# A change to a kernel

A Trainium2 kernel in Tile. Each change is traced through the code before it is run; then its result is given, and at the end why.

## The inputs

From the reference program:

~~~python
D_MODEL = 1024
BATCH = 1
SEQ = 256
DEPTH = 2
N_MIXERS = 2
EPS = 1e-6
D_FF = 2816
POOL_WINDOWS = (2, 4, 8, 16)
N_POOL_GROUPS = 4
POOL_GROUP = D_MODEL // N_POOL_GROUPS
N_HEADS = 16
HEAD_DIM = D_MODEL // N_HEADS
N_KV_GROUPS = 4
HEADS_PER_GROUP = N_HEADS // N_KV_GROUPS
ROPE_DIM = HEAD_DIM // 4
ROPE_THETA = 500000.0
CMP_BLOCK = 32
CMP_STRIDE = 16
CMP_HIDDEN = 256
SEL_BLOCK = 64
N_SELECT = 8
SEL_Q_BLOCK = 32
WINDOW = 256
WIN_Q_BLOCK = 128
Q_WIDTH = N_HEADS * HEAD_DIM
KV_WIDTH = N_KV_GROUPS * HEAD_DIM
GATE_WIDTH = 3 * N_HEADS
IN_WIDTH = Q_WIDTH + 6 * KV_WIDTH + GATE_WIDTH
SPLIT_POINTS = tuple(Q_WIDTH + i * KV_WIDTH for i in range(7))
N_POOL_LAYERS = (DEPTH + N_MIXERS - 1) // N_MIXERS
N_NSA_LAYERS = DEPTH // N_MIXERS
NEG_INF = -1e30
kernel_name = "hybrid_pool_nsa_macaron"
_drawn_inputs = setup_inputs
def setup_inputs(seed: int = 0) -> dict:
    key = jax.random.key(seed)
    ks = jax.random.split(key, 20)
    nrm = lambda k, shape, fan_in: jax.random.normal(k, shape, jnp.float32) * (fan_in ** -0.5)
    return {
        "x": jax.random.normal(ks[0], (BATCH, SEQ, D_MODEL), jnp.float32),
        "norm_gains": 1.0 + 0.05 * jax.random.normal(ks[1], (DEPTH, 6, D_MODEL), jnp.float32),
        "ffn_w_gate": nrm(ks[2], (DEPTH, 2, D_MODEL, D_FF), D_MODEL),
        "ffn_w_up": nrm(ks[3], (DEPTH, 2, D_MODEL, D_FF), D_MODEL),
        "ffn_w_down": nrm(ks[4], (DEPTH, 2, D_FF, D_MODEL), D_FF),
        "pool_w": nrm(ks[5], (N_POOL_LAYERS, N_POOL_GROUPS, POOL_GROUP, POOL_GROUP), POOL_GROUP),
        "pool_b": 0.01 * jax.random.normal(ks[6], (N_POOL_LAYERS, N_POOL_GROUPS, POOL_GROUP), jnp.float32),
        "pool_scale": 0.5 + 0.1 * jax.random.normal(ks[7], (N_POOL_LAYERS, D_MODEL), jnp.float32),
        "nsa_w_in": nrm(ks[8], (N_NSA_LAYERS, D_MODEL, IN_WIDTH), D_MODEL),
        "nsa_cmp_pos_k": 0.1 * jax.random.normal(ks[9], (N_NSA_LAYERS, CMP_BLOCK, HEAD_DIM), jnp.float32),
        "nsa_cmp_pos_v": 0.1 * jax.random.normal(ks[10], (N_NSA_LAYERS, CMP_BLOCK, HEAD_DIM), jnp.float32),
        "nsa_cmp_wk1": nrm(ks[11], (N_NSA_LAYERS, CMP_BLOCK * HEAD_DIM, CMP_HIDDEN), CMP_BLOCK * HEAD_DIM),
        "nsa_cmp_wk2": nrm(ks[12], (N_NSA_LAYERS, CMP_HIDDEN, HEAD_DIM), CMP_HIDDEN),
        "nsa_cmp_wv1": nrm(ks[13], (N_NSA_LAYERS, CMP_BLOCK * HEAD_DIM, CMP_HIDDEN), CMP_BLOCK * HEAD_DIM),
        "nsa_cmp_wv2": nrm(ks[14], (N_NSA_LAYERS, CMP_HIDDEN, HEAD_DIM), CMP_HIDDEN),
        "nsa_w_o": nrm(ks[15], (N_NSA_LAYERS, Q_WIDTH, D_MODEL), Q_WIDTH),
    }
def setup_inputs(seed=0):
    import zlib
    import numpy as np
    out = dict(_drawn_inputs(seed))
    spreads = {}
    factors = {'nsa_cmp_pos_k': 5.817}
    for name, (base, spread) in spreads.items():
        noise = np.random.default_rng([zlib.crc32(name.encode()), seed]).standard_normal(out[name].shape)
        drawn = base * np.exp(spread * noise) if base else spread * noise
        out[name] = __import__('jax').numpy.asarray(drawn.astype(out[name].dtype))
    for name, factor in factors.items():
        out[name] = (out[name] * factor).astype(out[name].dtype)
    return out
~~~

## The kernel

This version passes the check below. Parts that the changes do not touch are left out, as marked.

~~~python
from contextlib import ExitStack
import numpy as np
import concourse.bass as bass
import concourse.tile as tile
from concourse import mybir
from concourse._compat import with_exitstack
F32 = mybir.dt.float32
F32R = mybir.dt.float32r
BF16 = mybir.dt.bfloat16
AF = mybir.ActivationFunctionType
OP = mybir.AluOpType
AX = mybir.AxisListType
PSUM = bass.MemoryType.PSUM
P = 128
S = 256
NT = S // P
DM = 1024
KD = DM // P
FF = 2816
EPS = 1e-6
WINDOWS = (2, 4, 8, 16)
NH, HD, NG, NR = 16, 64, 4, 4
# ... lines 23 to 31 stand in the diff
    q = np.arange(P)
    c["amask"] = np.where(q[None, :] <= q[:, None], 0.0, NEG).astype(np.float32)
    pos = np.arange(S)
    end = np.arange(16) * 16 + 31
    cm = np.where((end[None, :] <= pos[:, None]) & (np.arange(16)[None, :] < NCMP), 0.0, NEG)
    c["cmask"] = np.ascontiguousarray(cm.reshape(NT, P, 16).transpose(1, 0, 2).reshape(P, NT * 16)).astype(np.float32)
    c["anyv"] = np.ascontiguousarray((pos >= 31).reshape(NT, P).T).astype(np.float32)
    inv = (np.float32(1) / (np.float32(THETA) ** (np.arange(0, ROPE, 2, dtype=np.float32) / np.float32(ROPE)))).astype(np.float32)
    ang = pos.astype(np.float32)[:, None] * inv[None, :]
    cs = np.concatenate([np.cos(ang), np.sin(ang)], axis=1).astype(np.float32)
    c["rope"] = np.ascontiguousarray(cs.reshape(NT, P, ROPE).transpose(1, 0, 2).reshape(P, NT * ROPE))
# ... lines 43 to 56 stand in the diff
    return np.concatenate([a[:, :, n0:n0 + n].reshape(P, k * n) for n0, n in chunks], axis=1)
def _rows(w):
    k = w.shape[0] // P
    return np.ascontiguousarray(w.reshape(k, P, w.shape[1]).transpose(1, 0, 2).reshape(P, k * w.shape[1]))
def _layout(x, norm_gains, ffn_w_gate, ffn_w_up, ffn_w_down, pool_w, pool_b, pool_scale,
            nsa_w_in, nsa_cmp_pos_k, nsa_cmp_pos_v, nsa_cmp_wk1, nsa_cmp_wk2,
            nsa_cmp_wv1, nsa_cmp_wv2, nsa_w_o):
    a = {}
    a["x"] = np.ascontiguousarray(x.reshape(S, DM))
# ... lines 66 to 73 stand in the diff
    w = nsa_w_in[0]
    sl = lambda i: w[:, 1024 + 256 * i:1280 + 256 * i]
    gt = w[:, 2560:2608]
    w = np.concatenate([sl(0), gt[:, :24], sl(1), gt[:, 24:], sl(2), sl(4), w[:, :512], sl(3), sl(5), w[:, 512:1024]], axis=1)
    a["win"] = _chunked(w, IN_CHUNKS)
    a["posk"] = np.ascontiguousarray(nsa_cmp_pos_k[0].reshape(16, P).T)
    a["posv"] = np.ascontiguousarray(nsa_cmp_pos_v[0].reshape(16, P).T)
    a["wk1"] = _rows(nsa_cmp_wk1[0])
    a["wv1"] = _rows(nsa_cmp_wv1[0])
    k2 = nsa_cmp_wk2[0].reshape(2, P, 64).transpose(1, 0, 2)
# ... lines 84 to 101 stand in the diff
    ident, amask = csm[:, 0:128], csm[:, 128:256]
    cmask = csm[:, 256:288].rearrange("p (t n) -> p t n", t=NT)
# ... lines 104 to 150 stand in the diff
        r = pp.tile([P, 1], F32, name="rs", bufs=4)
# ... lines 152 to 317 stand in the diff
            for q in V:
                nc.vector.memset(q[:, :, :, 0::2, :].bitcast(F32), 0.0)
            pos = np_.tile([P, 2, 2, 8], F32, name="pos")
            nc.sync.dma_start(pos[:, 0], d["posk"].rearrange("p (a b) -> p a b", a=2))
            nc.sync.dma_start(pos[:, 1], d["posv"].rearrange("p (a b) -> p a b", a=2))
            wk2 = np_.tile([P, 2, P], F32, name="wk2")
# ... lines 324 to 356 stand in the diff
                s_ = rope[:, t, None, 8:16].to_broadcast([P, 2 * n, 8])
                A = np_.tile([P, n, 2, 8], F32, name="rA", bufs=1)
                B = np_.tile([P, n, 2, 8], F32, name="rB", bufs=1)
                w = np_.tile([P, n, 2, 8], F32, name="rV", bufs=1)
                nc.vector.tensor_copy(w, v)
                wf = w.rearrange("p h a b -> p (h a) b")
                nc.vector.tensor_mul(A.rearrange("p h a b -> p (h a) b"), wf, c_)
# ... lines 364 to 373 stand in the diff
                nc.scalar.activation(kd, kr.rearrange("p (h e) -> p h e", h=8)[:, :, None, :].to_broadcast([P, 8, 2, HD]), AF.Copy)
                for br in range(2):
                    pt = psG.tile([P, NG, P], F32, name="g")
# ... lines 377 to 382 stand in the diff
                ph = psG.tile([P, 512], F32, name="g")
                for ab in range(2):
                    w1 = raw_piece(d[("wk1", "wv1")[kv]][:, ab * 2048:(ab + 1) * 2048]).rearrange("p (l n) -> p l n", l=8)
                    for l in range(8):
                        nc.tensor.matmul(ph[:64, :256], Z[kv][:, ab, l].rearrange("p g n -> p (g n)"), w1[:, l, :],
                                         start=ab == 0 and l == 0, stop=ab == 1 and l == 7)
                e = np_.tile([64, 256], F32, name="he", bufs=1)
                nc.scalar.activation(e, ph[:64, :256], AF.Exp, scale=-1.0)
                nc.vector.tensor_scalar(e, e, 1.0, None, op0=OP.add)
                nc.vector.reciprocal(e, e)
                hid = np_.tile([64, 256], F32, name="hid", bufs=1)
                nc.vector.tensor_mul(hid, e, ph[:64, :256])
                pt = psG.tile([P, 2, 64], F32, name="g")
                for c in range(2):
                    nc.tensor.transpose(pt[:, c, :], hid[:, c * P:(c + 1) * P], ident[:64, :64])
                nc.vector.tensor_copy(hidT[:, kv, :, :, :15], pt.rearrange("p c (g n) -> p c g n", g=NG)[:, :, :, :15])
            kbd = np_.tile([P, NG, 2, 16], F32, name="kbd")
            nc.vector.memset(kbd, 0.0)
            pk = psG.tile([P, NG, 16], F32, name="g")
# ... lines 402 to 407 left out
            for c in range(2):
                vb = np_.tile([P, 8, HD], F32, name=f"VB{c}")
                pv = psG.tile([P, HD], F32, name="g")
                rep = np_.tile([P, 2, 2, NR, 16], F32, name="rep", bufs=1)
                for k in range(2):
                    nc.vector.tensor_copy(rep[:, k], hidT[:, 1, k, 2 * c:2 * c + 2, None, :].to_broadcast([P, 2, NR, 16]))
                for k in range(2):
                    nc.tensor.matmul(pv, rep[:, k].rearrange("p a b c -> p (a b c)"), wv2[:, k, :],
                                     start=k == 0, stop=k == 1)
                nc.vector.tensor_mul(vb, pv[:, None, :].to_broadcast([P, 8, HD]), bmask[:, :, None].to_broadcast([P, 8, HD]))
                VB.append(vb)
            qT = {}
            PcT = {}
# ... lines 421 to 432 stand in the diff
                    for k in range(4):
                        nc.tensor.transpose(pt[:, k, :], qs[:, k * P:(k + 1) * P], ident)
                    q = tuple(np_.tile([P, 4, P], F32R, name=f"q{'hl'[i]}{c}{t}") for i in range(2))
                    split(q, pt)
                    qT[c, t] = q
                    sc = psG.tile([P, 8, 16], F32, name="g")
                    for k in range(4):
                        nc.tensor.matmul(sc[:, 2 * k:2 * k + 2, :].rearrange("p a b -> p (a b)"), qn[:, k, :],
                                         kbd[:, 2 * c + k // 2].rearrange("p a b -> p (a b)"), start=True, stop=True)
                    e = np_.tile([P, 8, 16], F32, name="ce", bufs=2)
                    bc = lambda v: v[:, :, None].to_broadcast([P, 8, 16])
                    nc.vector.tensor_add(e, sc, cmask[:, t, None, :].to_broadcast([P, 8, 16]))
                    st = np_.tile([P, 2, 8], F32, name="cst", bufs=2)
                    nc.vector.tensor_reduce(st[:, 0], e, axis=AX.X, op=OP.max)
                    nc.vector.tensor_sub(e, e, bc(st[:, 0]))
                    nc.scalar.activation(e, e, AF.Exp)
                    nc.vector.tensor_reduce(st[:, 1], e, axis=AX.X, op=OP.add)
                    nc.vector.reciprocal(st[:, 1], st[:, 1])
                    nc.vector.tensor_mul(st[:, 1], st[:, 1], gates[t][:, 8 * c:8 * c + 8])
                    nc.vector.tensor_mul(e, e, bc(st[:, 1]))
                    pt = psG.tile([P, P], F32, name="g")
                    nc.tensor.transpose(pt, e.rearrange("p a b -> p (a b)"), ident)
                    pc = np_.tile([P, P], F32, name=f"PcT{c}{t}")
                    nc.vector.tensor_copy(pc, pt)
                    PcT[c, t] = pc
            OT = [None, None]
            def unit(t, g):
# ... lines 460 to 464 left out
                st = np_.tile([P, 2, 8], F32, name="ast", bufs=2)
                for pr in range(2):
                    sp = psA.tile([P, DM], F32, name="acc")
                    sv = sp.rearrange("p (h c) -> p h c", h=2)[:, :, :2 * nk].rearrange("p h (b k) -> p h b k", b=2)
                    pk_ = 2 * (g % 2) + pr
                    for par in range(2):
                        rs = slice(par * 64, (par + 1) * 64)
                        o = sv[:, par]
                        A = [v[rs, pk_, :] for v in q]
                        B = [v[rs, g, :, :nk] for v in kT]
# ... lines 475 to 479 left out
                    pe = np_.tile([P, 4, S], F32, name="big", bufs=3)
                    for a in range(4):
                        i = pr * 4 + a
                        nc.scalar.activation(pe[:, a, :nk], sv[:, a // 2, a % 2, :], AF.Exp, bias=st[:, 0, i:i + 1], accum_out=st[:, 1, i:i + 1])
                    Ps.append(pe)
                r = np_.tile([P, 8], F32, name="ar", bufs=2)
                nc.vector.reciprocal(r, st[:, 1])
                for br in range(2):
                    nc.vector.tensor_mul(r[:, br::2], r[:, br::2], gates[t][:, 16 + br * 16 + 4 * g:16 + br * 16 + 4 * g + 4])
                for pr in range(2):
                    nc.gpsimd.tensor_tensor(Ps[pr][:, :, :nk], Ps[pr][:, :, :nk],
                                            r[:, pr * 4:pr * 4 + 4, None].to_broadcast([P, 4, nk]), op=OP.mult)
                o = psG.tile([P, 2, P], F32, name="g")
                for pr in range(2):
                    nc.tensor.matmul(o[:, pr, :], VB[c][:, 4 * (g % 2) + 2 * pr:4 * (g % 2) + 2 * pr + 2, :].rearrange("p a b -> p (a b)"),
                                     PcT[c, t], start=pr == 0, stop=False, skip_group_check=True)
                nblk = 2 * (t + 1)
                n = 0
                for br in range(2):
                    for kt in range(t + 1):
                        pt = psG.tile([P, 2, 2, P], F32, name="g")
                        for pr in range(2):
                            for par in range(2):
                                nc.tensor.transpose(pt[:, par, pr, :], Ps[pr][:, par * 2 + br, kt * P:(kt + 1) * P], ident)
                        hl = tuple(np_.tile([P, 2, 2, P], F32R, name=f"PT{'hl'[i]}", bufs=2) for i in range(2))
                        split(hl, pt)
                        n += 1
                        for par in range(2):
                            A = [v[:, kt, br, 2 * g + 1 - par:2 * g + 3 - par, :].rearrange("p a b -> p (a b)") for v in V]
                            B = [v[:, par] for v in hl]
                            last = n == nblk and par == 1
                            nc.tensor.matmul(o, A[0], B[0], start=False, stop=False, skip_group_check=True)
# ... lines 512 to 550 stand in the diff
    nsa(gain(8), 9)
    ffn(1, 1, gain(10), 11, last=True)
def kernel(**inputs):
    import concourse.bacc as bacc
    from concourse.bass_utils import run_bass_kernel_spmd
    arrays = _layout(**{k: np.asarray(v) for k, v in inputs.items()})
    nc = bacc.Bacc("TRN2", target_bir_lowering=False, num_devices=1)
# ... lines 558 to 564 stand in the diff
~~~

## The check

Each version is built for the chip and then run in the instruction-level simulator with its race detector on. The run must end, and the outputs must be finite and agree with the reference within bounds. A version can fail by a data race, a semaphore race, a deadlock, NaN or inf, wrong values, a read of memory that it has not written, or a refusal by the build. The simulator fills memory that was never written with NaN and refuses most reads of bytes that still belong to an earlier tile. Tile gives a tile its slot at its first write; tiles of one tag take their slots in the order in which the code first writes them, while other ready work may be reordered; a deadlock over slots is found when the kernel is built.

## Change 1, to the kernel above

~~~diff
--- before.py
+++ after.py
@@ -23,9 +23,11 @@
 ROPE = 16
 THETA = 500000.0
 NCMP = 15
-CHUNKS = [(0, 512), (512, 512), (1024, 512), (1536, 512), (2048, 512), (2560, 256)]
+NU = FF // 256
+UNITS = [(u * 256, 256) for u in range(NU)]
 IN_CHUNKS = [(0, 280), (280, 280), (560, 512), (1072, 512), (1584, 512), (2096, 512)]
 NEG = -1e30
+TC = dict(schedule_with_timeline_sim=True)
 def _const_arrays():
     c = {}
     c["ident"] = np.eye(P, dtype=np.float32)
@@ -43,14 +45,16 @@
     c["bmask"] = (np.arange(P)[:, None] // 16 == np.arange(8)[None, :]).astype(np.float32)
     small = np.concatenate([c[k] for k in ("ident", "amask", "cmask", "anyv", "rope", "bmask")], axis=1)
     band = np.zeros((4, S, S), np.float32)
-    inv_cnt = np.zeros((4, S), np.float32)
+    icnt = np.zeros((P, 4, NT), np.float32)
     for g, w in enumerate(WINDOWS):
         cnt = np.minimum(pos + 1, w)
         d = pos[None, :] - pos[:, None]
         band[g] = ((d >= 0) & (d < w)).astype(np.float32) - np.eye(S, dtype=np.float32) * cnt[None, :]
-        inv_cnt[g] = np.float32(1) / cnt.astype(np.float32)
-    band = np.ascontiguousarray(band.reshape(4, NT, P, S).transpose(2, 0, 1, 3).reshape(P, 4 * NT * S))
-    return np.ascontiguousarray(small), band, inv_cnt.reshape(1, 4 * S)
+        icnt[:, g, :] = (np.float32(1) / cnt.astype(np.float32)).reshape(NT, P).T
+    band = np.stack([band[:, :P, :P], band[:, :P, P:], band[:, P:, P:]], axis=1)
+    band = np.ascontiguousarray(band.transpose(2, 0, 1, 3).reshape(P, 12 * P))
+    small = np.concatenate([small, icnt.reshape(P, 4 * NT)], axis=1)
+    return np.ascontiguousarray(small), band
 def _chunked(w, chunks):
     k = w.shape[0] // P
     a = w.reshape(k, P, w.shape[1]).transpose(1, 0, 2)
@@ -66,8 +70,8 @@
     a["gains"] = np.ascontiguousarray(norm_gains.reshape(12, DM))
     for i in range(2):
         for j in range(2):
-            a[f"wg{i}{j}"] = _chunked(ffn_w_gate[i, j], CHUNKS)
-            a[f"wu{i}{j}"] = _chunked(ffn_w_up[i, j], CHUNKS)
+            a[f"wg{i}{j}"] = _chunked(ffn_w_gate[i, j], UNITS)
+            a[f"wu{i}{j}"] = _chunked(ffn_w_up[i, j], UNITS)
             a[f"wd{i}{j}"] = _rows(ffn_w_down[i, j])
     a["pw"] = np.ascontiguousarray(pool_w[0].reshape(4, 2, P, 256).transpose(2, 0, 1, 3).reshape(P, 2048))
     a["pbs"] = np.ascontiguousarray(np.concatenate([pool_b[0].reshape(1, DM), pool_scale[0].reshape(1, DM)], axis=0))
@@ -84,18 +88,17 @@
     a["wk2"] = np.ascontiguousarray(np.concatenate([k2, k2], axis=2).reshape(P, 256))
     a["wv2"] = _rows(nsa_cmp_wv2[0])
     a["wo"] = _rows(nsa_w_o[0])
-    a["c_small"], a["c_band"], a["c_icnt"] = _const_arrays()
+    a["c_small"], a["c_band"] = _const_arrays()
     return a
 @with_exitstack
 def _trunk(ctx: ExitStack, tc: tile.TileContext, d, out):
     nc = tc.nc
     pp = ctx.enter_context(tc.tile_pool(name="pp", bufs=1))
-    wp = ctx.enter_context(tc.tile_pool(name="wp", bufs=1))
+    wp = ctx.enter_context(tc.tile_pool(name="wp", bufs=3))
     psA = ctx.enter_context(tc.tile_pool(name="psA", bufs=2, space=PSUM))
     psG = ctx.enter_context(tc.tile_pool(name="psG", bufs=4, space=PSUM))
     x = [pp.tile([P, DM], F32, name=f"x{t}") for t in range(NT)]
-    for t in range(NT):
-        nc.sync.dma_start(x[t], d["x"][t * P:(t + 1) * P, :])
+    nc.sync.dma_start(x[0], d["x"][0:P, :])
     NSM = d["c_small"].shape[1]
     csm = pp.tile([P, NSM], F32, name="csm")
     nc.sync.dma_start(csm, d["c_small"])
@@ -104,47 +107,46 @@
     anyv = csm[:, 288:290]
     rope = csm[:, 290:322].rearrange("p (t n) -> p t n", t=NT)
     bmask = csm[:, 322:330]
+    icnt = csm[:, 330:338].rearrange("p (g t) -> p g t", g=4)
     neghalf = pp.tile([P, 1], F32, name="neghalf")
     nc.vector.memset(neghalf, -0.5)
     def gain(n):
         g = pp.tile([P, DM], F32, name="gain", bufs=2)
         nc.sync.dma_start(g, d["gains"][n:n + 1, :].to_broadcast([P, DM]))
         return g
-    wpool2 = [None]
-    cnt = [0]
-    def slot(n):
-        k = cnt[0]
-        cnt[0] += 1
-        if wpool2[0] is not None and k % 7 >= 3:
-            return wpool2[0]
-        return wp
+    H = [slice(h * 512, (h + 1) * 512) for h in range(2)]
     def raw_piece(src):
         n = src.shape[1]
-        r = wp.tile([P, 2048], F32, name="raw", bufs=2)
+        r = pp.tile([P, 2048], F32, name="raw", bufs=2)
         nc.sync.dma_start(r[:, :n], src)
         return r[:, :n]
-    def piece(src):
+    def piece(src, pool=None, tag="w", bufs=3, step=2048):
         n = src.shape[1]
         r = raw_piece(src)
-        pool = slot(n)
-        b = 3 if pool is wp else 4
-        hi = pool.tile([P, 2048], F32R, name="whi", bufs=b)
-        lo = pool.tile([P, 2048], F32R, name="wlo", bufs=b)
-        nc.scalar.activation(hi[:, :n], r, AF.Copy)
-        nc.vector.tensor_tensor(lo[:, :n], r, hi[:, :n].bitcast(F32), op=OP.subtract)
+        pool = pool or wp
+        hi = pool.tile([P, 2048], F32R, name=tag + "hi", bufs=bufs)
+        lo = pool.tile([P, 2048], F32R, name=tag + "lo", bufs=bufs)
+        for a in range(0, n, step):
+            b = min(n, a + step)
+            nc.scalar.activation(hi[:, a:b], r[:, a:b], AF.Copy)
+            nc.vector.tensor_tensor(lo[:, a:b], r[:, a:b], hi[:, a:b].bitcast(F32), op=OP.subtract)
         return hi[:, :n], lo[:, :n]
-    def view(pr, pat, **kw):
-        return tuple(v.rearrange(pat, **kw) for v in pr)
+    def ksplit(pr, k):
+        v = [q.rearrange("p (k n) -> p k n", k=k) for q in pr]
+        return [(v[0][:, i, :], v[1][:, i, :]) for i in range(k)]
     def mm3(o, A, B, start, stop):
         nc.tensor.matmul(o, A[0], B[0], start=start, stop=False)
         nc.tensor.matmul(o, A[0], B[1], start=False, stop=False)
         nc.tensor.matmul(o, A[1], B[0], start=False, stop=stop)
+    def split(dst, src):
+        nc.scalar.activation(dst[0], src, AF.Copy)
+        nc.vector.tensor_tensor(dst[1], src, dst[0].bitcast(F32), op=OP.subtract)
     def rstd(src, half):
         s = pp.tile([P, 2], F32, name="ssq", bufs=4)
         k = 4.0 if half else 1.0
         for h in range(2):
-            j = pp.tile([P, 512], BF16, name="junk", bufs=2)
-            nc.scalar.activation(j, src[:, h * 512:(h + 1) * 512], AF.Square,
+            j = pp.tile([P, 512], BF16, name="junk", bufs=1)
+            nc.scalar.activation(j, src[:, H[h]], AF.Square,
                                  scale=(2.0 if half else 1.0) / 32.0, accum_out=s[:, h:h + 1])
         v = pp.tile([P, 1], F32, name="ms", bufs=4)
         nc.vector.tensor_scalar(v, s[:, 0:1], s[:, 1:2], EPS * k, op0=OP.add, op1=OP.add)
@@ -152,166 +154,175 @@
         nc.gpsimd.tensor_tensor(r, v, neghalf, op=OP.pow)
         return r
     def post(t, f, g, half, last=False):
+        fg = pp.tile([P, DM], F32, name="fx", bufs=2)
+        for h in range(2):
+            nc.vector.tensor_mul(fg[:, H[h]], f[:, H[h]], g[:, H[h]])
         r = rstd(f, half)
         for h in range(2):
-            sl = slice(h * 512, (h + 1) * 512)
-            y = pp.tile([P, 512], F32, name="y", bufs=3)
-            nc.vector.scalar_tensor_tensor(y, f[:, sl], r, g[:, sl], op0=OP.mult, op1=OP.mult)
-            nc.vector.tensor_add(x[t][:, sl], x[t][:, sl], y)
+            nc.vector.scalar_tensor_tensor(x[t][:, H[h]], fg[:, H[h]], r, x[t][:, H[h]], op0=OP.mult, op1=OP.add)
             if last:
-                nc.sync.dma_start(out[t * P:(t + 1) * P, sl], x[t][:, sl])
-    def norm(t, g):
-        r = rstd(x[t], False)
-        xn = pp.tile([P, DM], F32, name="xn", bufs=1)
-        for h in range(2):
-            sl = slice(h * 512, (h + 1) * 512)
-            nc.vector.scalar_tensor_tensor(xn[:, sl], x[t][:, sl], r, g[:, sl], op0=OP.mult, op1=OP.mult)
-        return xn
-    def split(dst, src):
-        nc.scalar.activation(dst[0], src, AF.Copy)
-        nc.vector.tensor_tensor(dst[1], src, dst[0].bitcast(F32), op=OP.subtract)
-    def xT_tiles(t):
-        return tuple(pp.tile([P, KD, P], F32R, name=f"xT{'hl'[i]}{t}") for i in range(2))
-    def normT(t, g):
-        xn = norm(t, g)
-        xT = xT_tiles(t)
+                nc.sync.dma_start(out[t * P:(t + 1) * P, H[h]], x[t][:, H[h]])
+    def scaled(t, g):
+        xg = pp.tile([P, DM], F32, name="fx", bufs=2)
+        nc.gpsimd.tensor_tensor(xg[:, H[0]], x[t][:, H[0]], g[:, H[0]], op=OP.mult)
+        nc.vector.tensor_mul(xg[:, H[1]], x[t][:, H[1]], g[:, H[1]])
+        return xg
+    def transposeT(src, dst):
         for h in range(2):
             pt = psG.tile([P, 4, P], F32, name="g")
             for k in range(4):
-                nc.tensor.transpose(pt[:, k, :], xn[:, (4 * h + k) * P:(4 * h + k + 1) * P], ident)
-            split([xT[i][:, 4 * h:4 * h + 4, :] for i in range(2)], pt)
-        return xT
-    def ffn(i, j, g_pre, g_post, last=False):
+                nc.tensor.transpose(pt[:, k, :], src[:, (4 * h + k) * P:(4 * h + k + 1) * P], ident)
+            split([q[:, 4 * h:4 * h + 4, :] for q in dst], pt)
+    def normT(t, g, xT):
+        xg = scaled(t, g)
+        r = rstd(x[t], False)
+        for h in range(2):
+            nc.vector.tensor_scalar(xg[:, H[h]], xg[:, H[h]], r, None, op0=OP.mult)
+        transposeT(xg, [q[:, :, t * P:(t + 1) * P] for q in xT])
+    def xT_tiles():
+        return tuple(pp.tile([P, KD, S], F32R, name=f"xT{i}") for i in "hl")
+    def ffn(i, j, g_pre, g_post, last=False, first=False):
         wg, wu, wd = d[f"wg{i}{j}"], d[f"wu{i}{j}"], d[f"wd{i}{j}"]
-        with tc.tile_pool(name="fp", bufs=2) as fp:
-            wpool2[0] = fp
-            xT = [normT(t, g_pre) for t in range(NT)]
+        with tc.tile_pool(name="fp", bufs=2, reuse_waits="tile") as fp:
+            cnt = [0]
+            def load(w, u, fine=False):
+                c = cnt[0] % 4
+                cnt[0] += 1
+                src = w[:, u * 2048:(u + 1) * 2048]
+                pr = piece(src, step=1024 if fine else 2048) if c < 3 else piece(src, fp, "x", 1, 1024 if fine else 2048)
+                return ksplit(pr, 8)
+            xT = xT_tiles()
+            normT(0, g_pre, xT)
+            G = [load(wg, 0, True)]
+            if first:
+                nc.sync.dma_start(x[1], d["x"][P:S, :])
+            normT(1, g_pre, xT)
+            G.append(load(wg, 1, True))
+            U = [load(wu, u, True) for u in range(2)]
             gp = gain(g_post)
             acc = [psA.tile([P, DM], F32, name="acc") for t in range(NT)]
-            def up(w, n0, n):
-                base = 8 * n0
-                if n == 512:
-                    ps = [view(piece(w[:, base + h * 2048:base + (h + 1) * 2048]), "p (k n) -> p k n", k=4) for h in range(2)]
-                    return [(q[0][:, k, :], q[1][:, k, :]) for q in ps for k in range(4)]
-                q = view(piece(w[:, base:base + 8 * n]), "p (k n) -> p k n", k=8)
-                return [(q[0][:, k, :], q[1][:, k, :]) for k in range(8)]
-            def down_pieces(n0, n):
-                b0 = n0 // P
-                r = []
-                for b in range(0, n // P, 2):
-                    q = view(piece(wd[:, (b0 + b) * DM:(b0 + b + 2) * DM]), "p (k n) -> p k n", k=2)
-                    r += [(q[0][:, k, :], q[1][:, k, :]) for k in range(2)]
-                return r
-            def down(t, c, hT, W):
-                nb = CHUNKS[c][1] // P
-                for b in range(nb):
-                    A = (hT[0][:, b, :], hT[1][:, b, :])
-                    for h in range(2):
-                        sl = slice(h * 512, (h + 1) * 512)
-                        mm3(acc[t][:, sl], A, (W[b][0][:, sl], W[b][1][:, sl]),
-                            c == 0 and b == 0, c == len(CHUNKS) - 1 and b == nb - 1)
-            hTs, Ws = {}, {}
-            for c, (n0, n) in enumerate(CHUNKS):
-                G = up(wg, n0, n)
-                U = up(wu, n0, n)
-                pg = {}
-                order = [(0, 0), (0, 1), (1, 0), (1, 1)] if c == 0 else [(0, 0), (1, 0), (0, 1), (1, 1)]
-                for t, w in order:
-                    pg[t, w] = psG.tile([P, 512], F32, name="g")
-                    B = (G, U)[w]
-                    for k in range(KD):
-                        mm3(pg[t, w][:, :n], (xT[t][0][:, k, :], xT[t][1][:, k, :]), B[k], k == 0, k == KD - 1)
-                Ws[c] = down_pieces(n0, n)
+            A = lambda t, k: [q[:, k, t * P:(t + 1) * P] for q in xT]
+            hT, WD = {}, {}
+            def gated(pg, pu):
+                sg = fp.tile([P, 512], F32, name="sg", bufs=2)
+                nc.scalar.activation(sg, pg, AF.Silu)
+                nc.vector.tensor_mul(sg, sg, pu)
+                return sg
+            def down(t, us, half_outer=False):
+                its = [(u, b, h) for u in us for b in range(2) for h in range(2)]
+                if half_outer:
+                    its.sort(key=lambda q: q[2])
+                for u, b, h in its:
+                    L = [q[:, b, t * P:(t + 1) * P] for q in hT[u]]
+                    mm3(acc[t][:, H[h]], L, [q[:, H[h]] for q in WD[u][b]],
+                        u == 0 and b == 0, u == NU - 1 and b == 1)
+            def load_down(u):
+                WD[u] = ksplit(piece(wd[:, u * 2048:(u + 1) * 2048], fp, "d", 3), 2)
+            pf = {}
+            for t in range(NT):
+                for w, B in enumerate((G, U)):
+                    o = psG.tile([P, 512], F32, name="g")
+                    pf[t, w] = o
+                    for u in range(2):
+                        for k in range(KD):
+                            mm3(o[:, u * 256:(u + 1) * 256], A(t, k), B[u][k], k == 0, k == KD - 1)
+            h01 = tuple(fp.tile([P, 4, S], F32R, name=f"h01{q}", bufs=1) for q in "hl")
+            for t in range(NT):
+                h = gated(pf[t, 0], pf[t, 1])
+                pt = psG.tile([P, 4, P], F32, name="g")
+                for b in range(4):
+                    nc.tensor.transpose(pt[:, b, :], h[:, b * P:(b + 1) * P], ident)
+                split([q[:, :, t * P:(t + 1) * P] for q in h01], pt)
+            for u in range(2):
+                hT[u] = [q[:, 2 * u:2 * u + 2, :] for q in h01]
+                load_down(u)
+            LAG = 3
+            todo = {0: 0, 1: 0}
+            for u in range(2, NU):
+                W = (load(wg, u), load(wu, u))
+                ps = []
+                for w in range(2):
+                    o = psG.tile([P, 2, S], F32, name="g")
+                    ps.append(o)
+                    for b in range(2):
+                        for k in range(KD):
+                            L = [q[:, b * P:(b + 1) * P] for q in W[w][k]]
+                            mm3(o[:, b, :], L, [q[:, k, :] for q in xT], k == 0, k == KD - 1)
+                h = gated(*[o.rearrange("p a b -> p (a b)") for o in ps])
+                q = tuple(fp.tile([P, 2, S], F32R, name=f"hT{q}", bufs=5) for q in "hl")
+                split([v.rearrange("p a b -> p (a b)") for v in q], h)
+                hT[u] = q
+                load_down(u)
                 for t in range(NT):
-                    sg = fp.tile([P, 512], F32, name="sg")
-                    nc.scalar.activation(sg[:, :n], pg[t, 0][:, :n], AF.Silu)
-                    h = fp.tile([P, 512], F32, name="h")
-                    nc.vector.tensor_mul(h[:, :n], sg[:, :n], pg[t, 1][:, :n])
-                    pt = psG.tile([P, 4, P], F32, name="g")
-                    for b in range(n // P):
-                        nc.tensor.transpose(pt[:, b, :], h[:, b * P:(b + 1) * P], ident)
-                    hT = tuple(fp.tile([P, 4, P], F32R, name=f"hT{'hl'[q]}{t}") for q in range(2))
-                    split([q[:, :n // P, :] for q in hT], pt[:, :n // P, :])
-                    hTs[c, t] = hT
-                if c and c < len(CHUNKS) - 1:
-                    for t in range(NT):
-                        down(t, c - 1, hTs[c - 1, t], Ws[c - 1])
-            L = len(CHUNKS) - 1
-            for t in range(NT):
-                for c in (L - 1, L):
-                    down(t, c, hTs[c, t], Ws[c])
-            for t in range(NT):
+                    upto = u - 1 if t == 0 else min(u - 1, NU - 1 - LAG)
+                    n = 2 if u == 2 else 1
+                    us = [v for v in range(todo[t], upto + 1)]
+                    if us:
+                        down(t, us)
+                        todo[t] = us[-1] + 1
+            for t in range(NT):
+                down(t, list(range(todo[t], NU)), True)
                 post(t, acc[t], gp, True, last)
-            wpool2[0] = None
     def pool_mixer(g_pre, g_post):
-        with tc.tile_pool(name="mp", bufs=1) as mp:
-            bandf = mp.tile([P, 2048], F32, name="bandf")
-            nc.sync.dma_start(bandf, d["c_band"])
-            band = mp.tile([P, 4, NT, S], F32R, name="band")
-            nc.vector.tensor_copy(band.rearrange("p a b c -> p (a b c)"), bandf)
-            icnt = mp.tile([P, 4, S], F32, name="icnt")
-            nc.sync.dma_start(icnt.rearrange("p a b -> p (a b)"), d["c_icnt"].to_broadcast([P, 4 * S]))
+        with tc.tile_pool(name="mp", bufs=1, reuse_waits="tile") as mp:
+            band = mp.tile([P, 4, 3, P], F32R, name="band")
+            nc.scalar.activation(band.rearrange("p a b c -> p (a b c)"), raw_piece(d["c_band"]), AF.Copy)
             pbs = mp.tile([P, 2, DM], F32, name="pbs")
             for q in range(2):
                 nc.sync.dma_start(pbs[:, q, :], d["pbs"][q:q + 1, :].to_broadcast([P, DM]))
-            W = view(piece(d["pw"]), "p (g k n) -> p g k n", g=4, k=2)
+            W = ksplit(piece(d["pw"], step=1024), 8)
             gp = gain(g_post)
-            hh = []
-            for t in range(NT):
-                xn = norm(t, g_pre)
-                hl = tuple(mp.tile([P, DM], F32R, name=f"h{'hl'[q]}{t}") for q in range(2))
-                for h in range(2):
-                    split([q[:, h * 512:(h + 1) * 512] for q in hl], xn[:, h * 512:(h + 1) * 512])
-                hh.append(hl)
-            dT = []
-            for g in range(4):
-                pt = psG.tile([P, 2, S], F32, name="g")
-                for k in range(2):
-                    ch = (2 * g + k) * P
-                    n = 0
-                    for t in range(NT):
-                        for q in range(2):
-                            nc.tensor.matmul(pt[:, k, :], hh[t][q][:, ch:ch + P], band[:, g, t, :], start=n == 0, stop=n == 3)
-                            n += 1
-                df = mp.tile([P, 2, S], F32, name="df", bufs=2)
-                nc.vector.tensor_mul(df, pt, icnt[:, g:g + 1, :].to_broadcast([P, 2, S]))
-                hl = tuple(mp.tile([P, 2, S], F32R, name=f"d{'hl'[q]}", bufs=4) for q in range(2))
-                split(hl, df)
-                dT.append(hl)
-            for t in range(NT):
+            ys = []
+            for t in range(NT):
+                xg = scaled(t, g_pre)
+                r = rstd(x[t], False)
+                xT = tuple(mp.tile([P, KD, P], F32R, name=f"px{q}{t}") for q in "hl")
+                transposeT(xg, xT)
                 acc = psA.tile([P, DM], F32, name="acc")
                 for g in range(4):
                     for k in range(2):
-                        mm3(acc[:, g * 256:(g + 1) * 256], [q[:, k, t * P:(t + 1) * P] for q in dT[g]],
-                            (W[0][:, g, k, :], W[1][:, g, k, :]), k == 0, k == 1)
-                m = mp.tile([P, DM], F32, name="m", bufs=2)
+                        mm3(acc[:, g * 256:(g + 1) * 256], [q[:, 2 * g + k, :] for q in xT], W[2 * g + k], k == 0, k == 1)
+                y = tuple(mp.tile([P, DM], F32R, name=f"py{q}{t}") for q in "hl")
                 for h in range(2):
-                    sl = slice(h * 512, (h + 1) * 512)
-                    nc.vector.tensor_add(m[:, sl], acc[:, sl], pbs[:, 0, sl])
-                    nc.vector.tensor_mul(m[:, sl], m[:, sl], pbs[:, 1, sl])
+                    nc.scalar.activation(y[0][:, H[h]], acc[:, H[h]], AF.Copy, scale=r)
+                    nc.vector.scalar_tensor_tensor(y[1][:, H[h]], acc[:, H[h]], r, y[0][:, H[h]].bitcast(F32),
+                                                   op0=OP.mult, op1=OP.subtract)
+                ys.append(y)
+                o = psA.tile([P, DM], F32, name="acc")
+                for g in range(4):
+                    sl = slice(g * 256, (g + 1) * 256)
+                    its = [(b, q) for b in range(t + 1) for q in range(2)]
+                    for n, (b, q) in enumerate(its):
+                        nc.tensor.matmul(o[:, sl], band[:, g, t + b, :], ys[b][q][:, sl], start=n == 0, stop=n == len(its) - 1)
+                m = mp.tile([P, DM], F32, name=f"m{t}")
+                for g in range(4):
+                    sl = slice(g * 256, (g + 1) * 256)
+                    nc.vector.scalar_tensor_tensor(m[:, sl], o[:, sl], icnt[:, g, t:t + 1], pbs[:, 0, sl], op0=OP.mult, op1=OP.add)
+                for h in range(2):
+                    nc.vector.tensor_mul(m[:, H[h]], m[:, H[h]], pbs[:, 1, H[h]])
                 post(t, m, gp, False)
     def nsa(g_pre, g_post):
-        with tc.tile_pool(name="np", bufs=1) as np_:
-            xT = [normT(t, g_pre) for t in range(NT)]
-            gp = gain(g_post)
+        with tc.tile_pool(name="np", bufs=1, reuse_waits="tile") as np_:
             identr = np_.tile([P, P], F32R, name="identr")
             nc.vector.tensor_copy(identr, ident)
             amaskr = np_.tile([P, P], F32R, name="amaskr")
             nc.vector.tensor_copy(amaskr, amask)
             win = d["win"]
-            def in_pieces(c):
+            def in_pieces(c, step=2048):
                 n0, n = IN_CHUNKS[c]
-                r = []
-                for h in range(2):
-                    q = view(piece(win[:, 8 * n0 + 4 * h * n:8 * n0 + 4 * (h + 1) * n]), "p (k n) -> p k n", k=4)
-                    r += [(q[0][:, k, :], q[1][:, k, :]) for k in range(4)]
-                return r
+                o = 8 * n0
+                return [v for h in range(2) for v in ksplit(piece(win[:, o + 4 * h * n:o + 4 * (h + 1) * n], step=step), 4)]
             def proj(c, W, t):
                 n = IN_CHUNKS[c][1]
                 o = psG.tile([P, 512], F32, name="g")
                 for k in range(KD):
-                    mm3(o[:, :n], (xT[t][0][:, k, :], xT[t][1][:, k, :]), W[k], k == 0, k == KD - 1)
+                    mm3(o[:, :n], [q[:, k, t * P:(t + 1) * P] for q in xT], W[k], k == 0, k == KD - 1)
                 return o
+            xT = xT_tiles()
+            normT(0, g_pre, xT)
+            W2 = in_pieces(2, 1024)
+            normT(1, g_pre, xT)
+            gp = gain(g_post)
             gates = [np_.tile([P, 48], F32, name=f"gates{t}") for t in range(NT)]
             kT = tuple(np_.tile([P, NG, 2, S], F32R, name=f"kT{q}") for q in "hl")
             V = tuple(np_.tile([P, NT, 2, 9, HD], F32R, name=f"V{q}") for q in "hl")
@@ -324,33 +335,6 @@
             nc.sync.dma_start(wk2, d["wk2"].rearrange("p (a b) -> p a b", a=2))
             wv2 = np_.tile([P, 2, HD], F32, name="wv2")
             nc.sync.dma_start(wv2, d["wv2"].rearrange("p (a b) -> p a b", a=2))
-            Z = [np_.tile([P, 2, 8, NG, 16], F32, name="big", bufs=3) for _ in range(2)]
-            for z in Z:
-                nc.gpsimd.memset(z[:, 1, :, :, 15:16], 0.0)
-            for kv in range(2):
-                W = in_pieces(kv)
-                for t in range(NT):
-                    o = proj(kv, W, t)
-                    kc = pp.tile([P, 512], F32, name="y", bufs=3)
-                    kc = kc.rearrange("p (g a e) -> p g a e", g=NG, a=2)
-                    nc.scalar.activation(kc, o[:, :256].rearrange("p (g e) -> p g e", g=NG)[:, :, None, :].to_broadcast([P, NG, 2, HD]), AF.Copy)
-                    nc.scalar.activation(gates[t][:, kv * 24:(kv + 1) * 24], o[:, 256:280], AF.Exp, scale=-1.0)
-                    pt = psG.tile([P, NG, 8, 8, 2], F32, name="g")
-                    for g in range(NG):
-                        nc.tensor.transpose(pt[:, g].rearrange("p a b c -> p (a b c)"),
-                                            kc[:, g].rearrange("p a e -> p (a e)"), ident)
-                    for p in range(2):
-                        ps = slice(p * 64, (p + 1) * 64)
-                        for ab in range(2):
-                            skip = 1 if ab == 1 and t == 0 else 0
-                            nc.vector.tensor_tensor(
-                                Z[kv][ps, ab, :, :, t * 8 - ab + skip:(t + 1) * 8 - ab].rearrange("p l g n -> p g n l"),
-                                pt[ps, :, skip:, :, p],
-                                pos[ps, kv, ab, None, None, :].to_broadcast([64, NG, 8 - skip, 8]), op=OP.add)
-            for t in range(NT):
-                nc.vector.tensor_scalar(gates[t], gates[t], 1.0, None, op0=OP.add)
-                nc.vector.reciprocal(gates[t], gates[t])
-                nc.vector.tensor_scalar(gates[t][:, 0:16], gates[t][:, 0:16], anyv[:, t:t + 1], None, op0=OP.mult)
             def ropeT(src, n, t, s):
                 v = src.rearrange("p (h e) -> p h e", e=HD)[:, :, :16].rearrange("p h (a b) -> p h a b", a=2)
                 c_ = rope[:, t, None, 0:8].to_broadcast([P, 2 * n, 8])
@@ -364,10 +348,12 @@
                 nc.vector.tensor_mul(B.rearrange("p h a b -> p (h a) b"), wf, s_)
                 nc.vector.tensor_sub(v[:, :, 0], A[:, :, 0], B[:, :, 1])
                 nc.vector.tensor_add(v[:, :, 1], B[:, :, 0], A[:, :, 1])
-            W = in_pieces(2)
-            for t in range(NT):
+            Z = [np_.tile([P, 2, 8, NG, 16], F32, name="big", bufs=3) for _ in range(2)]
+            for z in Z:
+                nc.gpsimd.memset(z[:, 1, :, :, 15:16], 0.0)
+            def k_proj(W, t):
                 o = proj(2, W, t)
-                kr = pp.tile([P, 512], F32, name="y", bufs=3)
+                kr = np_.tile([P, 512], F32, name="y", bufs=3)
                 nc.scalar.activation(kr, o, AF.Copy)
                 ropeT(kr, 8, t, 0)
                 kd = np_.tile([P, 8, 2, HD], F32, name="big", bufs=3)
@@ -377,6 +363,42 @@
                     for g in range(NG):
                         nc.tensor.transpose(pt[:, g, :], kd[:, br * NG + g].rearrange("p a e -> p (a e)"), ident)
                     split([q[:, :, br, t * P:(t + 1) * P] for q in kT], pt)
+            def c_proj(kv, W, t):
+                o = proj(kv, W, t)
+                kc = np_.tile([P, 512], F32, name="y", bufs=3)
+                kc = kc.rearrange("p (g a e) -> p g a e", g=NG, a=2)
+                nc.scalar.activation(kc, o[:, :256].rearrange("p (g e) -> p g e", g=NG)[:, :, None, :].to_broadcast([P, NG, 2, HD]), AF.Copy)
+                nc.scalar.activation(gates[t][:, kv * 24:(kv + 1) * 24], o[:, 256:280], AF.Exp, scale=-1.0)
+                pt = psG.tile([P, NG, 8, 8, 2], F32, name="g")
+                for g in range(NG):
+                    nc.tensor.transpose(pt[:, g].rearrange("p a b c -> p (a b c)"),
+                                        kc[:, g].rearrange("p a e -> p (a e)"), ident)
+                for p in range(2):
+                    ps = slice(p * 64, (p + 1) * 64)
+                    for ab in range(2):
+                        skip = 1 if ab == 1 and t == 0 else 0
+                        nc.vector.tensor_tensor(
+                            Z[kv][ps, ab, :, :, t * 8 - ab + skip:(t + 1) * 8 - ab].rearrange("p l g n -> p g n l"),
+                            pt[ps, :, skip:, :, p],
+                            pos[ps, kv, ab, None, None, :].to_broadcast([64, NG, 8 - skip, 8]), op=OP.add)
+            k_proj(W2, 0)
+            W0 = in_pieces(0)
+            c_proj(0, W0, 0)
+            k_proj(W2, 1)
+            c_proj(0, W0, 1)
+            W1 = in_pieces(1)
+            for t in range(NT):
+                c_proj(1, W1, t)
+            for t in range(NT):
+                nc.vector.tensor_scalar(gates[t], gates[t], 1.0, None, op0=OP.add)
+                nc.vector.reciprocal(gates[t], gates[t])
+                nc.vector.tensor_scalar(gates[t][:, 0:16], gates[t][:, 0:16], anyv[:, t:t + 1], None, op0=OP.mult)
+            Wv = in_pieces(4)
+            for t in range(NT):
+                o = proj(4, Wv, t)
+                ov = o.rearrange("p (b g e) -> p b g e", b=2, g=NG)
+                for br in range(2):
+                    split([v[:, t, br, 1::2, :] for v in V], ov[:, br])
             hidT = np_.tile([P, 2, 2, NG, 16], F32, name="hidT")
             nc.vector.memset(hidT, 0.0)
             for kv in range(2):
@@ -421,12 +443,13 @@
             def q_chunk(c, W):
                 for t in range(NT):
                     o = proj(3 if c == 0 else 5, W, t)
-                    qs = pp.tile([P, 512], F32, name="y", bufs=3)
+                    qs = np_.tile([P, 512], F32, name="y", bufs=3)
                     nc.scalar.activation(qs, o, AF.Copy, scale=0.125)
                     pt = psG.tile([P, 4, P], F32, name="g")
                     for k in range(4):
                         nc.tensor.transpose(pt[:, k, :], qs[:, k * P:(k + 1) * P], ident)
-                    qn = np_.tile([P, 4, P], F32, name="t2", bufs=4)
+                    qn = np_.tile([P, 512], F32, name="y", bufs=3)
+                    qn = qn.rearrange("p (a b) -> p a b", a=4)
                     nc.scalar.activation(qn, pt, AF.Copy)
                     ropeT(qs, 8, t, 0)
                     pt = psG.tile([P, 4, P], F32, name="g")
@@ -512,39 +535,37 @@
                             nc.tensor.matmul(o, A[0], B[1], start=False, stop=False, skip_group_check=True)
                             nc.tensor.matmul(o, A[1], B[0], start=False, stop=last, skip_group_check=True)
                 if OT[t] is None:
-                    OT[t] = xT_tiles(t)
+                    if t == 0:
+                        ot = pp.tile([P, 2, KD, P], F32R, name="xTh")
+                    else:
+                        ot = np_.tile([P, 2, KD, P], F32R, name="ot1")
+                    OT[t] = [ot[:, i] for i in range(2)]
                 split([v[:, 2 * g:2 * g + 2, :] for v in OT[t]], o)
-            Wq0 = in_pieces(3)
-            q_chunk(0, Wq0)
-            Wv = in_pieces(4)
-            for t in range(NT):
-                o = proj(4, Wv, t)
-                ov = o.rearrange("p (b g e) -> p b g e", b=2, g=NG)
-                for br in range(2):
-                    split([v[:, t, br, 1::2, :] for v in V], ov[:, br])
-            Wq1 = in_pieces(5)
-            q_chunk(1, Wq1)
-            for g in (0, 1, 2, 3):
-                unit(0, g)
-            wo = []
-            for h in range(4):
-                q = view(piece(d["wo"][:, h * 2048:(h + 1) * 2048]), "p (k n) -> p k n", k=2)
-                wo += [(q[0][:, k, :], q[1][:, k, :]) for k in range(2)]
-            def out_proj(t):
-                acc = psA.tile([P, DM], F32, name="acc")
-                for k in range(KD):
-                    A = (OT[t][0][:, k, :], OT[t][1][:, k, :])
-                    for h in range(2):
-                        sl = slice(h * 512, (h + 1) * 512)
-                        mm3(acc[:, sl], A, (wo[k][0][:, sl], wo[k][1][:, sl]), k == 0, k == KD - 1)
-                return acc
-            a0 = out_proj(0)
-            post(0, a0, gp, False)
-            for g in range(4):
-                unit(1, g)
-            a1 = out_proj(1)
-            post(1, a1, gp, False)
-    ffn(0, 0, gain(0), 1)
+            q_chunk(0, in_pieces(3))
+            unit(0, 0)
+            unit(0, 1)
+            W5 = in_pieces(5)
+            unit(1, 0)
+            unit(1, 1)
+            q_chunk(1, W5)
+            unit(0, 2)
+            unit(0, 3)
+            unit(1, 2)
+            unit(1, 3)
+            wo = [ksplit(piece(d["wo"][:, h * 2048:(h + 1) * 2048]), 2) for h in range(4)]
+            acc = [psA.tile([P, DM], F32, name="acc") for t in range(NT)]
+            def out_proj(t, h):
+                for k in range(2):
+                    for n in range(2):
+                        mm3(acc[t][:, H[n]], [q[:, 2 * h + k, :] for q in OT[t]], [q[:, H[n]] for q in wo[h][k]],
+                            h == 0 and k == 0, h == 3 and k == 1)
+            for t, h in ((0, 0), (1, 0), (0, 1), (0, 2), (0, 3)):
+                out_proj(t, h)
+            post(0, acc[0], gp, False)
+            for h in range(1, 4):
+                out_proj(1, h)
+            post(1, acc[1], gp, False)
+    ffn(0, 0, gain(0), 1, first=True)
     pool_mixer(gain(2), 3)
     ffn(0, 1, gain(4), 5)
     ffn(1, 0, gain(6), 7)
@@ -558,7 +579,7 @@
     arrays = {f"in_{k}": v for k, v in arrays.items()}
     d = {k[3:]: nc.dram_tensor(k, v.shape, mybir.dt.from_np(v.dtype), kind="ExternalInput").ap() for k, v in arrays.items()}
     o = nc.dram_tensor("out_0", (S, DM), F32, kind="ExternalOutput").ap()
-    with tile.TileContext(nc) as tc:
+    with tile.TileContext(nc, **TC) as tc:
         _trunk(tc, d, o)
     r = run_bass_kernel_spmd(nc, [arrays], core_ids=[0])
     return np.asarray(r.results[0]["out_0"]).reshape(1, S, DM)
~~~

### Trace

1. Hunks in order.
- Constants: `UNITS` is 11 units of 256, `TC` sets a scheduler option.
- `icnt` moves into `small` (columns 330:338). `band` becomes three 128×128 blocks per window.
- `wp` gets `bufs=3`, and only `x[0]` is loaded at the start.
- `raw` moves to `pp`. `piece` takes pool, tag, bufs and step.
- `post`, `scaled` and `normT` share tag `fx` (2 slots). `xT` becomes [P,8,256], tags `xTh`/`xTl`.
- `ffn` is rewritten: tags `whi/wlo` (3), `xhi/xlo` (1), `dhi/dlo` (3), `hT` (5), `h01`, `sg`, with `LAG = 3`.
- `pool_mixer` multiplies by W first, then by the band.
- `nsa`: `W2` is loaded early, `Z` moves, `k_proj` and `c_proj` interleave, `y` moves to `np_`, `qn` joins `y`.
- `OT[0]` takes tag `xTh`. Units interleave with `q_chunk`, and `out_proj` is interleaved over four `wo` pieces.

2. First reads. `x[1]` is loaded under `if first:` before `normT(1, ...)`, so that read is covered. `small` has 128+128+32+2+32+8 = 330 columns, so `icnt` at 330:338 lands on its own data.

3. Gate/up slots. `c = cnt % 4` puts G0, G1, U0 in `w` and U1 in `x`. All four are written before the `pf` loop and fit in 3+1 slots. Each later trip loads two pieces, and each waits only on matmuls of an earlier trip that are written earlier. psG holds four `pf` tiles. The first `pt` needs `pf[0,0]`, which the Silu in `gated` frees just before it.

4. PSUM groups. `o[:, u*256:(u+1)*256]` runs u=0 from start to stop before u=1 starts in the same bank. The Trainium skill, "PSUM — Partial Sum Buffer", says a first matmul clears the bank's bits but not its data, so a finished u=0 result survives. `acc[t][:, H[h]]` is 512 fp32, one bank per open group, so the two interleaved halves never share a zero region.

5. Down-weight slots. Can `dhi` (`bufs` 3) hold what `down` still needs?
- Before the loop: WD0 and WD1 take two slots.
- u=2: WD2 takes the third. `upto` is 1 for both t, so down(0,[0,1]) and down(1,[0,1]) run.
- u=3: WD3 takes a freed slot, and both t consume unit 2.
- u=8: `min(7, 11-1-3)` = 7, both consume unit 7, and todo = {8, 8}.
- u=9: WD9 is loaded, t=0 consumes 8, and t=1 has `range(8, 8)`, which is empty.
- u=10: WD10 is loaded. Live tiles are WD8, WD9, WD10, which is three. WD10 takes WD7's slot, whose last reader was in u=8.
- Tail: down(0,[10]), down(1,[8,9,10]). The stop flag falls on `u == NU - 1 and b == 1`, last in each half after the sort.
The count is exactly 3, so no cycle forms. `hT` has at most three live tiles in five slots.

6. Space in `ffn`, per partition.
- `pp`: x 8192, csm about 1376, gain 8192, raw 16384, junk 1024, fx 8192, xT 16384, small tiles under 500. About 60,200.
- `wp`: 6×8192 = 49,152.
- `fp`: x 16384, d 49152, sg 4096, h01 8192, hT 20480 = 98,304.
The total is about 207,700 B against about 208 KiB, leaving about 5,200 B.

7. Space in `nsa`. `np_`: identr and amaskr 1024, gates 384, kT 16384, V 18432, pos 128, wk2 1024, wv2 512, big 12288, y 6144, rA/rB/rV 1536, hidT 1024, he and hid 2048, kbd 512, VB 4096, rep 1024, q 16384, ce 1024, PcT 2048, PT 8192, ot1 8192, statistics about 400. That is about 102,800. With `pp` and `wp` the sum is about 212,150, roughly 800 B under the limit. Lines 402–407 and 460–464 are left out, so the margin cannot be confirmed.

8. Pool mixer. `band[:, g, t + b, :]` gives block 0 for (t=0,b=0), block 1 (rows :128, columns 128:) for (1,0) and block 2 for (1,1). The lhsT is [source, destination], as needed. Pooling over positions commutes with the channel matmul, and `r` scales token partitions before the band. `icnt[:, g, t:t+1]` is per destination token. psA: `acc` and `o` of t=0 are released by `y` and `m` before t=1 needs them. `Copy` with a pointer `scale=r` is new; "ScalarE: Activation LUTs" allows per-partition scale operands.

9. `w` slots in `nsa`. W2 takes 2 slots and W0's first half takes the third. W0's second half needs a W2 slot. W2 is last read in `k_proj(W2, 1)`, while `c_proj(0, W0, 0)`, written earlier, needs all of W0. Can `k_proj(W2, 1)` free W2 ahead of `c_proj(0, W0, 0)`? Its `proj` begins with `o = psG.tile([P, 512], F32, name="g")`.

10. Order of tag `g`. The code writes `g` tiles in this order: k0's `o`, k0's two `pt`, c00's `o`, c00's `pt`, then k1's `o`. Tiles of one tag are first written in code order.
- c00's `o` is first written at k=0, which uses W0's first half. That half has a slot, so this write can happen.
- c00's `pt` is first written by transposes of `kc`. `kc` is copied from `o[:, :256]` after k=7, which reads `W[7]` from W0's second half.
- W0's second half (`whi`, fourth tile) needs W2's first half released, and that needs the matmuls of `proj(2, W2, 1)` for k=0..3.
- Those matmuls first-write k1's `o`, which must follow c00's `pt`.
The chain closes on itself: c00 `pt` → W0 second half → k1 `o` → c00 `pt`. `bufs=3` in `piece` leaves no fourth slot, because `in_pieces` passes no other pool. Reordering ready work cannot break this cycle, since the tag order fixes one edge and slot release the other. This is a slot deadlock.

11. Remaining places, briefly.
- `big`: Z0 and Z1 hold two slots, and `kd` uses the third in turn, so no cycle.
- `xTh`: `OT[0]` is first written in `unit(0, 0)` into the single `xTh` slot. `xT` is read again in `q_chunk(1, W5)`, whose `g` tiles come later. The split waits, holding `o` of unit(0,0). `unit(0, 1)` also holds its `o`, and later units write `ot1` freely, so two `g` slots remain. The `PT` and `big` orders are not blocked, so this one may resolve.
- `wo`: four pieces use three slots. (0,0) and (1,0) free wo0 before (0,3) needs wo3, which closes that case.

12. Weighing. The cycle in step 10 rests on printed lines and holds on every schedule, and slot deadlocks are found at build. The space margin in step 7 is a possible earlier refusal but sums under the limit. The forecast is a deadlock reported when the kernel is built.

Verdict before the run: it deadlocks (chance of passing: 9 in 100).

### Result

The version deadlocked.

~~~text
DeadlockException: Deadlock detected!
Tile whi_5634 (needed by I-5636, InstActivation from kernel.py::131) is waiting for a slot of tag 'whi' (without tag= or offset=, a tile's tag is its name) of pool 'wp' (bufs=3); all of that tag's slots are held by whi_5512, whi_5520, whi_5628.
Tile raw_5769 (needed by I-5770, InstDMACopy from kernel.py::121) is waiting for a slot of tag 'raw' (without tag= or offset=, a tile's tag is its name) of pool 'pp' (bufs=2); all of that tag's slots are held by raw_5632, raw_5763.
Tile gain_7260 (needed by I-7261, InstDMACopy from kernel.py::115) is waiting for a slot of tag 'gain' (without tag= or offset=, a tile's tag is its name) of pool 'pp' (bufs=2); all of that tag's slots are held by gain_5554, gain_7165.
If the tiles on a line above must be live at the same time, raise bufs= for their tag or give some of them another tag.
  line 582, in kernel: with tile.TileContext(nc, **TC) as tc:
~~~

## Trying a fix

Step 10 of the trace found this cycle. Of the `whi` holders, `whi_5512` and `whi_5520` are the halves of `W2`, `whi_5628` is W0's first half, and `whi_5634` is its second. The repair must place W2's last reader ahead of W0's first `g` tile.

~~~diff
--- before.py
+++ after.py
@@ -384,6 +384,6 @@
             k_proj(W2, 0)
             W0 = in_pieces(0)
+            k_proj(W2, 1)
             c_proj(0, W0, 0)
-            k_proj(W2, 1)
             c_proj(0, W0, 1)
             W1 = in_pieces(1)
~~~

Both `k_proj` calls now need no W0 tile, so W2's slots come free and W0's second half takes one. W1's halves then follow released tiles. No tile is added, so space stays as it was. The remaining risk is `OT[0]` waiting on `xTh`: two pending `o` tiles leave two `g` slots, enough for the units and `q_chunk(1, W5)`. Numeric or left-out faults could still show, but a pass is likely. Chance of passing: 80 in 100.

The patched version passed the check.

The run confirms that the new order ends the deadlock, and the sums, space and values passed with it; the patched version was not run on a chip. The patch cures the fault for the check, giving up one interleaving of `k_proj` and `c_proj`. "The repair must place" is too strong: a fourth slot for `whi` and `wlo` would also break the cycle, at 16,384 B, which step 7's estimate has no room for.

## Why change 1 failed

Two rules decide the case: tiles of one tag are first written in code order, while a slot is freed only after the last use of its tile. Before the change, both `t` of one `in_pieces` result were projected before the next weights were needed, so a set's last reader never stood behind work on the next set.

On a chip. The build stops while the instructions are being ordered, so no program exists and nothing reaches a chip.

The trace in hindsight. Steps 9 and 10 decided it and hold: four `whi` tiles against three slots, closed by the order of tag `g`. Step 7 rested on left-out lines, and step 11's "may resolve" for `OT[0]` in tag `xTh` was a guess. The patched version keeps the pool sizes, `OT[0]`, the `dhi` count of three from step 5, the four `wo` pieces and `Copy` with `scale=r`. Its pass settles those doubts for the build and the simulator only.

To carry over. When calls that consume different sets of tiles of one tag are interleaved, count the tiles live between a set's load and its last reader against the tag's `bufs`. If the count exceeds it, check whether the reader that frees a slot first-writes, or waits for, a tile of a tag that code order places behind a tile whose first write needs the waiting one.
